# A change to a kernel

A Trainium2 kernel in Tile. Each change is traced through the code before it is run; then its result is given, and at the end why.

## The inputs

From the reference program:

~~~python
D_MODEL = 1024
BATCH = 1
SEQ = 128
DEPTH = 2
DEC_BATCH = 1
DEC_SEQ = 512
PAST_LEN = 128
GRID_W = 64
POS_BASE = 10000.0
EPS = 1e-6
N_MOD = 9
D_FF = 2816
N_HEADS_A = 16
HEAD_DIM_A = 64
D_INNER_A = N_HEADS_A * HEAD_DIM_A
N_GROUPS_A = 2
D_STATE = 128
CONV_A = 5
SSD_CHUNK = 128
D_XBC = D_INNER_A + 2 * N_GROUPS_A * D_STATE
POOL_WINDOWS = (2, 4, 8, 16)
N_POOL_GROUPS = len(POOL_WINDOWS)
POOL_GROUP_DIM = 128
D_POOL = N_POOL_GROUPS * POOL_GROUP_DIM
D_IN_EVEN = D_INNER_A + D_XBC + 2 * N_HEADS_A + D_POOL
D_OUT_EVEN = D_INNER_A + D_POOL
N_HEADS_C = 8
MLP_CHUNK = 128
D_C = 1024
HEAD_DIM_C = D_C // N_HEADS_C
D_D = 1024
CONV_D = 31
D_IN_ODD = 2 * D_C + 2 * D_D
D_OUT_ODD = D_C + D_D
N_EVEN = (DEPTH + 1) // 2
N_ODD = DEPTH // 2
kernel_name = 'hybrid_ssd_pool_gmlp_conformer_diffusion_step'
_first_inputs = setup_inputs
_narrow_inputs = setup_inputs
~~~

The reference program's inputs, by name, type and shape:

~~~text
x_prompt: float32 [1, 128, 1024]
x_sample: float32 [1, 512, 1024]
c: float32 [1, 1024]
state_ssd: float32 [1, 1, 2, 16, 64, 128]
c_ctx: float32 [1024]
w_mod: float32 [2, 1024, 9216]
b_mod: float32 [2, 9216]
norm_g: float32 [2, 3, 1024]
ffn_w_gate: float32 [2, 2, 1024, 2816]
ffn_w_up: float32 [2, 2, 1024, 2816]
ffn_w_down: float32 [2, 2, 2816, 1024]
ev_w_in: float32 [1, 1024, 3104]
ev_conv_w: float32 [1, 5, 1536]
ev_conv_b: float32 [1, 1536]
ev_dt_bias: float32 [1, 2, 16]
ev_a_log: float32 [1, 2, 16]
ev_d_skip: float32 [1, 16]
ev_ssd_norm_g: float32 [1, 1024]
ev_pool_w: float32 [1, 4, 128, 128]
ev_pool_scale: float32 [1, 512]
ev_w_out: float32 [1, 1536, 1024]
od_w_in: float32 [1, 1024, 4096]
od_v_ln_g: float32 [1, 1024]
od_v_ln_b: float32 [1, 1024]
od_sp_w: float32 [1, 8, 128, 128]
od_sp_b: float32 [1, 8, 128]
od_dw_w: float32 [1, 31, 1024]
od_dw_b: float32 [1, 1024]
od_cn_g: float32 [1, 1024]
od_cn_b: float32 [1, 1024]
od_w_out: float32 [1, 2048, 1024]
final_norm_g: float32 [1024]
~~~

## The kernel

This version passes the check below. Parts that the changes do not touch are left out, as marked.

~~~python
from contextlib import ExitStack
import numpy as np
import concourse.bass as bass
import concourse.bacc as bacc
import concourse.tile as tile
from concourse import mybir
from concourse.bass_utils import run_bass_kernel_spmd
F32 = mybir.dt.float32
F32R = mybir.dt.float32r
AF = mybir.ActivationFunctionType
ALU = mybir.AluOpType
PSUM = bass.MemoryType.PSUM
P = 128
D = 1024
KC = 8
T = 640
TH = 320
NP_TOK = 128
NCH = 5
DFF = 2816
NJ = 22
DEPTH = 2
# ... lines 23 to 31 stand in the diff
CONV_A = 5
CONV_D = 31
A, B = 0, 1
SL = (slice(0, TH), slice(TH, T))
SEGS = (((0, 128, 1), (128, 320, 0)), ((320, 640, 0),))
CV = {}
_o = 0
for _n, _w in (("b_mod", 2 * 72), ("norm_g", 2 * 3 * 8), ("final_g", 8), ("ev_cw", 5 * 12), ("ev_cb", 12),
               ("ssd_g", 8), ("pool_s", 4), ("dskip", 8), ("dw_w", 31 * 8), ("dw_b", 8), ("cn_g", 8),
               ("cn_b", 8), ("vln_g", 8), ("vln_b", 8)):
# ... lines 42 to 44 left out
def build(tc, ap):
    nc = tc.nc
    V, S, TE, G = nc.vector, nc.scalar, nc.tensor, nc.gpsimd
    ctx = ExitStack()
    with ctx:
        ctx.enter_context(tc.manual_schedule(engines={mybir.EngineType.PE}))
        cpool = ctx.enter_context(tc.tile_pool(name="consts", bufs=1))
        wpool = ctx.enter_context(tc.tile_pool(name="weights", bufs=1))
        spool = ctx.enter_context(tc.tile_pool(name="slabs", bufs=24))
        tpool = ctx.enter_context(tc.tile_pool(name="temps", bufs=8))
        pspool = ctx.enter_context(tc.tile_pool(name="psum", bufs=8, space=PSUM))
        state = {"pool": None, "ctx": None, "raw": None}
        uid = [0]
        def nm(p):
            uid[0] += 1
            return f"{p}_{uid[0]}"
# ... lines 61 to 73 stand in the diff
            return tpool.tile([P, cols], dt, tag="t", name=nm("tmp"))
        def psum(cols=512):
            return pspool.tile([P, cols], F32, tag="ps", name=nm("ps"))
        cv = cpool.tile([P, NCV], F32, name="cv")
        cst = cpool.tile([P, 3, P], F32, name="cst")
# ... lines 79 to 84 stand in the diff
        G.memset(ones_1, 1.0)
        G.memset(eps_t, EPS)
        def cvc(name, i):
            o = CV[name] + i
            return cv[:, o:o + 1]
        units = {}
        plan = []
        def add_unit(key, src, n, m):
            units[key] = (src, n, m)
            plan.append(key)
        for L in range(DEPTH):
            def ffn_units(f):
                for gi, (j0, j1) in enumerate(GROUPS):
# ... lines 98 to 111 left out
            else:
# ... lines 113 to 115 left out
                for q in range(2):
                    for kp in range(4):
                        add_unit(("ov", q, kp), ap["wov"][q, kp], 2, 512)
                for j in range(8):
                    add_unit(("ou", j), ap["woi"][j], 8, 128)
                for m in range(8):
                    add_unit(("ooc", m), ap["woo"][m, :, 0:8 * P], 8, 128)
                for m in range(8):
                    add_unit(("ood", m), ap["woo"][m, :, 8 * P:16 * P], 8, 128)
            ffn_units(1)
        loaded = {}
        wpos = [0]
# ... lines 128 to 141 stand in the diff
                wpos[0] += 1
        index = {k: i for i, k in enumerate(plan)}
        def W(key):
            prefetch(index[key] + LOOK)
            return loaded[key]
        mst = {}
        def open_mod():
            mst["ctx"] = ExitStack()
            mst["pool"] = mst["ctx"].enter_context(tc.tile_pool(name=nm("modw"), bufs=1, side="right",
                                                                reuse_waits="tile"))
            mst["crow"] = [mst["pool"].tile([P, D], F32, tag=f"crow{i}", name=nm("crow")) for i in range(2)]
            for i, t in enumerate(mst["crow"]):
                nc.scalar.dma_start(out=t, in_=ap["cc"][i].partition_broadcast(P))
                S.activation(out=t, in_=t, func=AF.Silu)
        def close_mod():
            mst["ctx"].close()
        def mod_items():
            for L in range(DEPTH):
                for idxs in ((0, 1), (2,), (3, 4), (5,), (6, 7), (8,)):
                    if L == 0 and idxs == (0, 1):
                        continue
                    for c in range(KC):
                        for idx in idxs:
                            yield L, idx, c
# ... lines 166 to 172 stand in the diff
                V.tensor_tensor_reduce(out=junk, in0=w, in1=mst["crow"][cond], scale=1.0,
                                       scalar=cvc("b_mod", L * 72 + idx * KC + c), op0=ALU.mult, op1=ALU.add,
                                       accum_out=mod[:, L, idx, c, cond:cond + 1])
            m = mod[:, L, idx, c, :]
            if idx in (1, 4, 7):
                V.tensor_scalar(out=m, in0=m, scalar1=1.0, scalar2=cvc("norm_g", (L * 3 + idx // 3) * 8 + c),
                                op0=ALU.add, op1=ALU.mult)
            elif idx in (2, 8):
                V.tensor_scalar(out=m, in0=m, scalar1=0.5, scalar2=None, op0=ALU.mult)
            done.add((L, idx, c))
        def pump(n):
            for _ in range(n):
                it = next(items, None)
# ... lines 186 to 194 left out
        acc = [None, None]
        def stats(H, src):
            sq = tmp()
            S.activation(out=sq, in_=src, func=AF.Square)
            if acc[H] is None:
                acc[H] = sq
            else:
                V.tensor_add(acc[H], acc[H], sq)
        def finish(H):
            ps = psum()
            TE.matmul(ps[:, :TH], lhsT=ones_d, rhs=acc[H], start=True, stop=True)
            rs = tmp()
            S.activation(out=rs, in_=ps[:, :TH], func=AF.Sqrt, bias=eps_t)
            V.reciprocal(rs, rs)
            acc[H] = None
            return rs
# ... lines 211 to 213 left out
        def apply_mod(H, c, rs, L, isc, ish, hnh, hnl):
            t = tmp()
            o = SL[H].start
            for (a, b, cond) in SEGS[H]:
                V.scalar_tensor_tensor(out=t[:, a - o:b - o], in0=x[c][:, a:b], scalar=mcol(L, isc, c, cond),
                                       in1=rs[:, a - o:b - o], op0=ALU.mult, op1=ALU.mult)
                S.activation(out=hnh[c][:, a:b], in_=t[:, a - o:b - o], func=AF.Identity,
                             bias=mcol(L, ish, c, cond))
                V.scalar_tensor_tensor(out=hnl[c][:, a:b], in0=t[:, a - o:b - o], scalar=mcol(L, ish, c, cond),
                                       in1=hnh[c][:, a:b], op0=ALU.add, op1=ALU.subtract)
        def mm3(ps, wh, wl, xh, xl, start, stop):
            TE.matmul(ps, lhsT=wh, rhs=xh, start=start, stop=False)
            TE.matmul(ps, lhsT=wh, rhs=xl, start=False, stop=False)
            TE.matmul(ps, lhsT=wl, rhs=xh, start=False, stop=stop)
        def run_units(H, keys, hnh, hnl, kouter=False, mid=None):
            pss = []
            ws = []
            for key in keys:
                ws.append(W(key))
                pss.append(psum())
# ... lines 234 to 240 stand in the diff
                        one(i, k)
                    if mid and k in mid:
                        mid[k]()
            else:
                for i in range(len(keys)):
                    for k in range(8):
                        one(i, k)
            return pss
        def x_update(H, m, ps, L, gidx):
            o = SL[H].start
            for (a, b, cond) in SEGS[H]:
                V.scalar_tensor_tensor(out=x[m][:, a:b], in0=ps[:, a - o:b - o], scalar=mcol(L, gidx, m, cond),
                                       in1=x[m][:, a:b], op0=ALU.mult, op1=ALU.add)
        def out_task(H, m, key, sh, sl, L, gidx, last):
            wh, wl = W(key)
# ... lines 256 to 262 stand in the diff
        def out_phase(keys, sh, sl, L, gidx, last, nxt=None, lag=3):
            if not last:
                for m in range(8):
                    for H in (A, B):
                        out_task(H, m, keys[m], sh, sl, L, gidx, False)
                return None
            seq = []
            for i in range(8 + lag):
                if i < 8:
                    seq.append((A, i))
                if i >= lag:
                    seq.append((B, i - lag))
# ... lines 275 to 300 stand in the diff
        def startup(keys):
            sctx = ExitStack()
            sp = sctx.enter_context(tc.tile_pool(name="startup", bufs=1, side="right"))
            ccol = sp.tile([P, 2 * KC], F32, name="ccol")
            nc.scalar.dma_start(out=ccol, in_=ap["ccol"])
# ... lines 306 to 333 left out
            def block(b):
# ... lines 335 to 343 left out
                for q in range(4):
                    TE.matmul(pt[:, 2 * q:2 * q + 2], lhsT=r[:, q * P:(q + 1) * P], rhs=msel, start=True, stop=True)
                for q in range(2):
                    c = 2 * b + q
                    V.tensor_scalar(out=mod[:, 0, 0, c, :], in0=pt[:, 2 * q:2 * q + 2], scalar1=cvc("b_mod", c),
                                    scalar2=None, op0=ALU.add)
                    m = mod[:, 0, 1, c, :]
                    V.tensor_scalar(out=m, in0=pt[:, 4 + 2 * q:6 + 2 * q], scalar1=cvc("b_mod", KC + c), scalar2=1.0,
                                    op0=ALU.add, op1=ALU.add)
                    V.tensor_scalar(out=m, in0=m, scalar1=cvc("norm_g", c), scalar2=None, op0=ALU.mult)
            rs = {}
            rs[A] = finish(A)
            rs[B] = finish(B)
            hnh = [slab(F32R) for _ in range(KC)]
            hnl = [slab(F32R) for _ in range(KC)]
            ws = [W(k) for k in keys]
            pss = {H: [psum() for _ in keys] for H in (A, B)}
            for b in range(4):
                block(b)
                for c in (2 * b, 2 * b + 1):
                    for H in (A, B):
                        apply_mod(H, c, rs[H], 0, 1, 0, hnh, hnl)
# ... lines 366 to 372 stand in the diff
        def ffn(L, f, prev):
            isc, ish, ig = (1, 0, 2) if f == 0 else (7, 6, 8)
            keys = [[("g", L, f, j), ("u", L, f, j)] for j in range(NJ)]
            hh, hl = {}, {}
            def post(H, j, pg, pu):
                if j not in hh:
                    hh[j] = slab(F32R, "p")
                    hl[j] = slab(F32R, "p")
                sg = tmp()
                S.activation(out=sg, in_=pg[:, :TH], func=AF.Silu)
                V.tensor_mul(sg, sg, pu[:, :TH])
# ... lines 384 to 390 stand in the diff
                for H in (A, B):
                    pu, = run_units(H, keys[1][1:], hnh, hnl)
# ... lines 393 to 399 stand in the diff
                post(A, 1, pa[2], pa[3])
                pb = run_units(B, keys[0] + keys[1], hnh, hnl, kouter=True)
                post(B, 0, pb[0], pb[1])
                post(B, 1, pb[2], pb[3])
            for gi, (j0, j1) in enumerate(GROUPS):
                for j in range(max(j0, 2), j1):
                    for H in (A, B):
                        pg, pu = run_units(H, keys[j], hnh, hnl)
                        post(H, j, pg, pu)
                    pump(3 if (L, f) == (0, 0) else 2)
                if gi < len(GROUPS) - 1:
# ... lines 411 to 413 left out
            def last(nxt):
                j0, j1 = GROUPS[-1]
                out_phase([("d", L, f, len(GROUPS) - 1, m) for m in range(8)], [hh[j] for j in range(j0, j1)],
                          [hl[j] for j in range(j0, j1)], L, ig, True, nxt)
            return last
        def c5(t):
            return t.rearrange("p (c t) -> p c t", t=P)
        def psum5():
            return ((psum(), 0, 3), (psum(), 3, 5))
        def ps5_at(ps, c, rows=slice(0, P)):
            t, c0, _ = ps[0] if c < 3 else ps[1]
            return t[rows, (c - c0) * P:(c - c0 + 1) * P]
        def even(prev):
            first = [("ei", "dt"), ("ei", 0), ("ei", 1), ("ei", 2)]
# ... lines 428 to 434 stand in the diff
            def pad_tile(n, zeros):
                t = ph.tile([P, n], F32, tag="s", name=nm("pad"))
                for a, b in zeros:
                    G.memset(t[:, a:b], 0.0)
                return t
            def fill(H, ps, pad, p0, s0):
                o = SL[H].start
                for (a, b, cond) in SEGS[H]:
                    d = a + p0 if cond == 1 else a - P + s0
                    S.copy(pad[:, d:d + b - a], ps[:, a - o:b - o])
# ... lines 445 to 448 left out
            def conv_post(H, u, ps):
# ... lines 450 to 454 left out
                pad = pads.pop(u)
                ci = u + 8 if u < 4 else u - 4
                ac = ph.tile([P, 642], F32, tag="s", name=nm("cacc"))
# ... lines 458 to 471 left out
            def pool_post(H, u, ps):
# ... lines 473 to 478 left out
                pad = pads.pop(u)
                cur = pad
                lo, hi = 0, 664
                sh = 1
                for step in range(g + 1):
                    nx = ph.tile([P, 664], F32, tag="s", name=nm("pl"))
                    if step == 0:
                        V.tensor_add(nx[:, 1:664], pad[:, 0:663], pad[:, 1:664])
                        lo, hi = 1, 664
                    else:
                        V.tensor_add(nx[:, lo + sh:hi - sh], cur[:, lo:hi - 2 * sh], cur[:, lo + 2 * sh:hi])
                        lo, hi = lo + sh, hi - sh
# ... lines 491 to 498 left out
            def pool_mm(g):
                yph[g] = slab(F32R)
                ypl[g] = slab(F32R)
                for H in (A, B):
                    ps = psum()
                    TE.matmul(ps[:, :TH], lhsT=poolw[:, g, :], rhs=pooled[g][:, SL[H]], start=True, stop=True)
                    t = tmp()
                    S.activation(out=t, in_=ps[:, :TH], func=AF.Copy, scale=cvc("pool_s", g))
                    split(t, yph[g][:, SL[H]], ypl[g][:, SL[H]])
# ... lines 508 to 522 left out
            wst = big("wst", [P, NCH, 32])
# ... lines 524 to 526 left out
            def dt_chain():
                ps = psum()
                pv = ps[:, :160].rearrange("p (c h) -> p c h", h=32)
# ... lines 530 to 534 left out
                bias = hrow[:, 0:1, :].to_broadcast([P, NCH, 32])
# ... lines 536 to 548 left out
            def cum_chain():
# ... lines 550 to 558 left out
                pv = pc[:, :160].rearrange("p (c h) -> p c h", h=32)
# ... lines 560 to 580 left out
            def b_chain(g):
                ps = psum5()
                for c in range(NCH):
                    TE.matmul(ps5_at(ps, c), lhsT=bc[g][:, c * P:(c + 1) * P], rhs=ident, start=True, stop=True)
                btok[g] = slab(F32, "p")
                for t, c0, c1 in ps:
                    S.copy(btok[g][:, c0 * P:c1 * P], t[:, :(c1 - c0) * P])
            def score_chain(g):
                ps = psum5()
                for c in range(NCH):
                    TE.matmul(ps5_at(ps, c), lhsT=bc[g][:, c * P:(c + 1) * P], rhs=bc[2 + g][:, c * P:(c + 1) * P],
                              start=True, stop=True)
                sle[g], sge[g] = slab(F32, "p"), slab(F32, "p")
                for t, c0, c1 in ps:
                    n = c1 - c0
                    for dst, tri in ((sle[g], tri_le), (sge[g], tri_ge)):
                        V.tensor_mul(c5(dst)[:, c0:c1, :], c5(t[:, :n * P]),
                                     tri[:, None, :].to_broadcast([P, n, P]))
            dt_post(A, pa[0])
            for i in range(3):
                conv_post(A, i, pa[1 + i])
            pb = run_units(B, first, hnh, hnl, kouter=True)
            dt_post(B, pb[0])
# ... lines 604 to 610 stand in the diff
                    conv_post(H, u, ps)
                if u in side:
                    side[u]()
            def z_task(H, j):
                def f():
                    ps, = run_units(H, [("ei", 12 + j)], hnh, hnl)
                    if H == A:
                        z[j] = slab(F32, "p")
                    S.activation(out=z[j][:, SL[H]], in_=ps[:, :TH], func=AF.Silu)
                return f
            def pool_task(H, g):
                def f():
                    ps, = run_units(H, [("ei", 20 + g)], hnh, hnl)
                    pool_post(H, 20 + g, ps)
                return f
            fillers = [z_task(H, j) for j in range(8) for H in (A, B)]
            fillers += [pool_task(H, g) for g in range(4) for H in (A, B)]
            def fill_one():
                if fillers:
                    fillers.pop(0)()
            xt, hf, hb, yps = {}, {}, {}, {}
            def tr_part(j):
                hf[j], hb[j] = slab(F32, "p"), slab(F32, "p")
                nc.sync.dma_start(out=hf[j][:, P:2 * P], in_=ap["st"][0, :, j * P:(j + 1) * P])
                nc.sync.dma_start(out=hb[j][:, 4 * P:5 * P], in_=ap["st"][1, :, j * P:(j + 1) * P])
                ps = psum5()
                for c in range(NCH):
                    TE.matmul(ps5_at(ps, c), lhsT=xs[j][:, c * P:(c + 1) * P], rhs=ident, start=True, stop=True)
                xt[j] = slab(F32, "p")
                for t, c0, c1 in ps:
                    S.copy(xt[j][:, c0 * P:c1 * P], t[:, :(c1 - c0) * P])
            def st_part(j):
                g = j // 4
                pst = []
                for d, cs in ((0, (0, 1, 2, 3)), (1, (0, 2, 3, 4))):
                    xw = slab(F32, "p")
                    w = wst[:, :, 16 * d + 2 * j:16 * d + 2 * j + 2]
                    V.tensor_mul(xw.rearrange("p (c h q) -> p c h q", c=NCH, h=2),
                                 xt[j].rearrange("p (c h q) -> p c h q", c=NCH, h=2),
                                 w[:, :, :, None].to_broadcast([P, NCH, 2, 64]))
                    p = psum()
                    for i, c in enumerate(cs):
                        TE.matmul(p[:, i * P:(i + 1) * P], lhsT=btok[g][:, c * P:(c + 1) * P],
                                  rhs=xw[:, c * P:(c + 1) * P], start=True, stop=True)
                    pst.append(p)
                fin = ph.tile([P, 2, P], F32, tag="fin", name=nm("fin"), bufs=1)
                for d in range(2):
                    S.copy(fin[:, d, :], pst[d][:, 0:P])
                nc.sync.dma_start(out=ap["ns"][:, :, j * P:(j + 1) * P].rearrange("d n q -> n d q"), in_=fin)
                for i in range(3):
                    for e in range(2):
# ... lines 662 to 664 left out
                        V.scalar_tensor_tensor(out=c5(hf[j])[:, c + 1, q], in0=c5(hf[j])[:, c, q],
# ... lines 666 to 672 left out
            def head_part(h):
# ... lines 674 to 693 left out
                for c in range(NCH):
                    S.activation(out=c5(Gm)[:, c, :], in_=c5(sge[g])[:, c, :], func=AF.Copy,
                                 scale=dt[:, c, 16 + h:17 + h])
# ... lines 697 to 701 left out
            def y_part(j):
                yp = psum5()
                for c in range(NCH):
                    for w in range(3 if c > 0 else 1):
                        for e in range(2):
                            q = slice(e * 64, e * 64 + 64)
                            Gm, ctf, ctb = heads[2 * j + e]
                            l, r = ((xt[j], Gm), (hf[j], ctf), (hb[j], ctb))[w]
                            TE.matmul(ps5_at(yp, c, q), lhsT=c5(l)[:, c, q], rhs=c5(r)[:, c, :],
                                      start=(w == 0), stop=(w == 2 or c == 0))
                for t, c0, c1 in yp:
                    sl = slice(c0 * P, c1 * P)
                    V.scalar_tensor_tensor(out=xs[j][:, sl], in0=xs[j][:, sl], scalar=cvc("dskip", j),
                                           in1=t[:, :(c1 - c0) * P], op0=ALU.mult, op1=ALU.add)
                    V.tensor_mul(z[j][:, sl], z[j][:, sl], xs[j][:, sl])
                for H in (A, B):
                    stats(H, z[j][:, SL[H]])
            tr_part(0)
            fill_one()
            st_part(0)
            head_part(0)
            fill_one()
            for j in range(8):
                head_part(2 * j + 1)
                fill_one()
                if j < 7:
                    tr_part(j + 1)
                if j == 3:
                    b_chain(1)
                fill_one()
                if j < 7:
                    st_part(j + 1)
                    if j == 3:
                        score_chain(1)
                    head_part(2 * j + 2)
                y_part(j)
            while len(fillers) > 2:
                fill_one()
            rs_y = [finish(A), finish(B)]
            for g in range(3):
                pool_mm(g)
            while fillers:
                fill_one()
            pool_mm(3)
            eop_tasks = [(H, m) for m in range(8) for H in (A, B)]
            for H, m in eop_tasks:
                out_task(H, m, eop[m], [yph[g] for g in range(4)], [ypl[g] for g in range(4)], 0, 5, False)
            yah, yal = [], []
            for j in range(8):
                yah.append(slab(F32R, "p"))
                yal.append(slab(F32R, "p"))
            for H in (A, B):
                for j in range(8):
                    t = tmp()
                    V.scalar_tensor_tensor(out=t, in0=z[j][:, SL[H]], scalar=cvc("ssd_g", j), in1=rs_y[H],
                                           op0=ALU.mult, op1=ALU.mult)
                    split(t, yah[j][:, SL[H]], yal[j][:, SL[H]])
            def last(nxt):
                out_phase([("eoa", m) for m in range(8)], yah, yal, 0, 5, True, nxt)
            return last
        def odd(prev):
            first = [("oga", 0), ("ogg", 0), ("oga", 1), ("ogg", 1)]
# ... lines 764 to 807 stand in the diff
                    for a, b in ((0, 15), (143, 158), (670, 685)):
                        G.memset(t[:, a:b], 0.0)
                    pads[j] = t
                sg = tmp()
                S.activation(out=sg, in_=pgg[:, :TH], func=AF.Sigmoid)
                o = SL[H].start
# ... lines 814 to 821 stand in the diff
            glu_post(B, 0, pb[0], pb[1])
            glu_post(B, 1, pb[2], pb[3])
# ... lines 824 to 831 stand in the diff
                          start=True, stop=True)
                for h in range(4 * hh, 4 * hh + 4):
                    V.scalar_tensor_tensor(out=spb[:, h, :], in0=ps[:, (h % 4) * P:(h % 4 + 1) * P],
                                           scalar=cvc("vln_b", h), in1=spb[:, h, :], op0=ALU.mult, op1=ALU.add)
            for q in range(2):
                pv = [psum() for _ in range(NCH)]
                for kp in range(4):
                    wh, wl = W(("ov", q, kp))
                    for kk in range(2):
# ... lines 841 to 856 stand in the diff
                V.tensor_scalar(out=vbig[:, c, :], in0=vbig[:, c, :], scalar1=vmv[:, c, 0:1], scalar2=vrs[:, c, :],
# ... lines 858 to 917 stand in the diff
        pv = ffn(0, 0, None)
        pv = even(pv)
        pv = ffn(0, 1, pv)
# ... lines 921 to 934 stand in the diff
    return np.ascontiguousarray(a.reshape(-1, P).T)
def constants():
    f = np.float32
    eye = np.eye(P, dtype=f)
# ... lines 939 to 942 left out
    quarter = D // 4
    freqs = np.exp((f(-np.log(10000.0)) * np.arange(quarter, dtype=f) / f(quarter)).astype(f)).astype(f)
    ar = np.arange(8, dtype=f)[:, None] * freqs
    ac = np.arange(GRID_W, dtype=f)[:, None] * freqs
# ... lines 947 to 951 left out
    for gi, win in enumerate(POOL_WINDOWS):
        for o, n in ((0, NP_TOK), (NP_TOK, T - NP_TOK)):
            t = np.arange(n)
            lo = np.clip(t - win // 2, 0, n)
            hi = np.clip(t - win // 2 + win, 0, n)
# ... lines 957 to 961 left out
    return dict(cst=cst, sel=sel, msel=msel, posr=posr, posc=posc, pinv=pinv)
def layout(i):
# ... lines 964 to 966 left out
    xt = np.concatenate([i["x_prompt"][0], i["x_sample"][0]], axis=0).T
# ... lines 968 to 1014 left out
~~~

## The check

Each version is built for the chip and then run in the instruction-level simulator with its race detector on. The run must end, and the outputs must be finite and agree with the reference within bounds. A version can fail by a data race, a semaphore race, a deadlock, NaN or inf, wrong values, a read of memory that it has not written, or a refusal by the build. The simulator fills memory that was never written with NaN and refuses most reads of bytes that still belong to an earlier tile. Tile gives a tile its slot at its first write; tiles of one tag take their slots in the order in which the code first writes them, while other ready work may be reordered; a deadlock over slots is found when the kernel is built. The race detector takes semaphore waits and drains, with what follows from them, as order. Queue order serves between TensorE's matmuls and transposes, except in the row-tile case below; on another engine it does not order a compute instruction's write after an earlier compute instruction's read, whatever the distance. It also counts as data races, when nothing orders them, two engines on one PSUM bank and 32-partition quadrant, reads included; two matmuls from different row tiles of one tiling mode into one bank and quadrant; and two Pool instructions in which different Q7 cores both read or both write the same 16 partitions, the cores being counted from each operand's start partition. A wait on an engine's compute instruction covers its earlier compute instructions. Most reads of SBUF or PSUM bytes last written under another tensor's name are refused, padding included.

## Change 1, to the kernel above

~~~diff
--- before.py
+++ after.py
@@ -23,9 +23,14 @@
 NMOD = 9
 NH = 16
 EPS = 1e-6
-WB = 11
+WB = 9
+S_UNITS = 5
+DB = 8
 RB = 3
 PE_TAPS = 4
+CONV_LATE = 3000
+SV_LAG = 3
+LN_AT = 11
 GRID_W = 64
 GROUPS = ((0, 8), (8, 15), (15, 22))
 POOL_WINDOWS = (2, 4, 8, 16)
@@ -61,13 +66,17 @@
         def slab(dt=F32, where="s", cols=T):
             pool = spool if where == "s" else state["pool"]
             return pool.tile([P, cols], dt, tag="s", name=nm("slab"))
-        def open_phase(bufs, raw=False):
+        yclose = []
+        def open_phase(bufs, rb):
             state["ctx"] = ExitStack()
             state["pool"] = state["ctx"].enter_context(tc.tile_pool(name=nm("phase"), bufs=bufs, reuse_waits="tile"))
-            state["raw"] = state["pool"] if raw else None
+            state["raw"] = state["pool"]
+            state["rb"] = rb
         def close_phase():
             if state["ctx"] is not None:
                 state["ctx"].close()
+                while yclose:
+                    yclose.pop().close()
                 state["ctx"] = None
                 state["raw"] = None
         def tmp(cols=TH, dt=F32):
@@ -79,6 +88,7 @@
         ident, tri_le, tri_ge = cst[:, 0, :], cst[:, 1, :], cst[:, 2, :]
         ones_d = cpool.tile([P, P], F32, name="ones_d")
         ones_1 = cpool.tile([P, P], F32, name="ones_1")
+        dummy = cpool.tile([P, 1], F32, name="dummy")
         eps_t = cpool.tile([P, 1], F32, name="eps_t")
         mod = cpool.tile([P, DEPTH, NMOD, KC, 2], F32, name="mod")
         G.memset(ones_d, 1.0 / D)
@@ -128,14 +138,28 @@
         LOOK = 2
         def load_unit(key):
             src, n, m = units[key]
-            rp, rtag, rb = (wpool, "w", WB) if state["raw"] is None else (state["raw"], "raw", RB)
+            rp, rtag, rb = (wpool, "w", WB) if state["raw"] is None else (state["raw"], "raw", state["rb"])
             raw = rp.tile([P, n, m], F32, tag=rtag, name=nm("wr"), bufs=rb)
             nc.sync.dma_start(out=raw, in_=src.rearrange("p (n m) -> p n m", m=m))
-            hi = wpool.tile([P, n, m], F32R, tag="w", name=nm("wh"), bufs=WB)
-            lo = wpool.tile([P, n, m], F32R, tag="w", name=nm("wl"), bufs=WB)
-            S.copy(hi, raw)
-            V.tensor_sub(lo, raw, hi)
-            loaded[key] = (hi, lo)
+            kind = key[0]
+            if kind == "d" and not (key[3] == len(GROUPS) - 1 and key[4] < S_UNITS):
+                pool, kw, step = state["pool"], dict(tag="wd", bufs=DB), n
+            elif kind in ("d", "eoa", "ood"):
+                pool, kw, step = (spool if key[-1] < S_UNITS else state["pool"]), dict(tag="s"), 4
+            elif kind in ("eop", "ooc"):
+                pool, kw, step = state["pool"], dict(tag="s"), 4
+            else:
+                pool, kw, step = wpool, dict(tag="w", bufs=WB), n
+            his, los = [], []
+            for k0 in range(0, n, step):
+                k1 = min(n, k0 + step)
+                hi = pool.tile([P, k1 - k0, m], F32R, name=nm("wh"), **kw)
+                lo = pool.tile([P, k1 - k0, m], F32R, name=nm("wl"), **kw)
+                S.copy(hi, raw[:, k0:k1, :])
+                V.tensor_sub(lo, raw[:, k0:k1, :], hi)
+                his += [hi[:, i, :] for i in range(k1 - k0)]
+                los += [lo[:, i, :] for i in range(k1 - k0)]
+            loaded[key] = (his, los)
         def prefetch(i):
             while wpos[0] < len(plan) and wpos[0] <= i:
                 load_unit(plan[wpos[0]])
@@ -166,7 +190,7 @@
         items = mod_items()
         done = set()
         def mod_item(L, idx, c):
-            w = mst["pool"].tile([P, D], F32, tag="wm", name=nm("wm"), bufs=2)
+            w = state["raw"].tile([P, D], F32, tag="raw", name=nm("wm"), bufs=state["rb"])
             nc.sync.dma_start(out=w, in_=ap["wm"][L, idx * KC + c])
             for cond in range(2):
                 junk = mst["pool"].tile([P, D], mybir.dt.bfloat16, tag="junk", name=nm("junk"), bufs=1)
@@ -234,7 +258,7 @@
             def one(i, k):
                 wh, wl = ws[i]
                 m = units[keys[i]][2]
-                mm3(pss[i][:m, :TH], wh[:, k, :], wl[:, k, :], hnh[k][:, SL[H]], hnl[k][:, SL[H]], k == 0, k == 7)
+                mm3(pss[i][:m, :TH], wh[k], wl[k], hnh[k][:, SL[H]], hnl[k][:, SL[H]], k == 0, k == 7)
             if kouter:
                 for k in range(8):
                     for i in range(len(keys)):
@@ -256,7 +280,7 @@
             n = len(sh)
             ps = psum()
             for k in range(n):
-                mm3(ps[:, :TH], wh[:, k, :], wl[:, k, :], sh[k][:, SL[H]], sl[k][:, SL[H]], k == 0, k == n - 1)
+                mm3(ps[:, :TH], wh[k], wl[k], sh[k][:, SL[H]], sl[k][:, SL[H]], k == 0, k == n - 1)
             x_update(H, m, ps, L, gidx)
             if last:
                 stats(H, x[m][:, SL[H]])
@@ -275,26 +299,30 @@
             ra = None
             for (H, m) in seq:
                 out_task(H, m, keys[m], sh, sl, L, gidx, True)
+                if H == A and m == 5:
+                    S.activation(out=dummy, in_=acc[A][:, 0:1], func=AF.Sqrt)
                 if H == B and m == 8 - lag:
                     ra = finish(A)
+                    if nxt:
+                        nxt(A, ra, range(0, 2))
             if nxt:
-                nxt(A, ra)
+                nxt(A, ra, range(2, KC))
         def boundary(first_keys, L, isc, ish, prev):
             need_mod(L, isc)
             need_mod(L, ish)
             hnh = [None] * KC
             hnl = [None] * KC
-            def nxt(H, rs):
-                if H == A:
+            def nxt(H, rs, cs):
+                if cs[0] == 0 and H == A:
                     prefetch(index[first_keys[-1]])
                     for c in range(KC):
                         hnh[c] = slab(F32R)
                         hnl[c] = slab(F32R)
-                for c in range(KC):
+                for c in cs:
                     apply_mod(H, c, rs, L, isc, ish, hnh, hnl)
             prev(nxt)
             def mid():
-                nxt(B, finish(B))
+                nxt(B, finish(B), range(KC))
             pa = run_units(A, first_keys, hnh, hnl, kouter=True, mid={1: mid})
             close_phase()
             return hnh, hnl, pa
@@ -366,7 +394,7 @@
                 for c in (2 * b, 2 * b + 1):
                     for H in (A, B):
                         for (wh, wl), ps in zip(ws, pss[H]):
-                            mm3(ps[:, :TH], wh[:, c, :], wl[:, c, :], hnh[c][:, SL[H]], hnl[c][:, SL[H]],
+                            mm3(ps[:, :TH], wh[c], wl[c], hnh[c][:, SL[H]], hnl[c][:, SL[H]],
                                 c == 0, c == 7)
             sctx.close()
             return hnh, hnl, pss
@@ -384,7 +412,7 @@
                 split(sg, hh[j][:, SL[H]], hl[j][:, SL[H]])
             if prev is None:
                 hnh, hnl, pss = startup(keys[0] + keys[1][:1])
-                open_phase(16, raw=True)
+                open_phase(16, RB)
                 open_mod()
                 for H in (A, B):
                     post(H, 0, pss[H][0], pss[H][1])
@@ -393,7 +421,7 @@
                     post(H, 1, pss[H][2], pu)
             else:
                 hnh, hnl, pa = boundary(keys[0] + keys[1], L, isc, ish, prev)
-                open_phase(16, raw=True)
+                open_phase(16, RB)
                 if (L, f) == (0, 1):
                     open_mod()
                 post(A, 0, pa[0], pa[1])
@@ -428,7 +456,7 @@
             hnh, hnl, pa = boundary(first, 0, 4, 3, prev)
             need_mod(0, 8)
             close_mod()
-            open_phase(29)
+            open_phase(30, 2)
             ph = state["pool"]
             def big(name, shape, dt=F32):
                 return ph.tile(shape, dt, tag=name, name=nm(name), bufs=1)
@@ -604,7 +632,7 @@
             for i in range(3):
                 conv_post(B, i, pb[1 + i])
             eop = [("eop", m) for m in range(8)]
-            side = {3: dt_chain, 5: cum_chain, 7: lambda: b_chain(0), 9: lambda: score_chain(0)}
+            side = {3: dt_chain, 7: cum_chain, 8: lambda: b_chain(0), 10: lambda: score_chain(0)}
             for u in range(3, 12):
                 for H in (A, B):
                     ps, = run_units(H, [("ei", u)], hnh, hnl)
@@ -764,44 +792,42 @@
             hnh, hnl, pa = boundary(first, 1, 4, 3, prev)
             pump(1000)
             close_mod()
-            open_phase(20)
+            open_phase(18, 3)
             ph = state["pool"]
-            def big(name, shape, dt=F32):
-                return ph.tile(shape, dt, tag=name, name=nm(name), bufs=1)
-            vbig = big("vbig", [P, NCH, D])
-            spw = big("spw", [P, 8, P])
-            spb = big("spb", [P, 8, P])
-            vst = big("vst", [P, NCH, 2, 6])
-            vmv = big("vmv", [P, NCH, 2])
+            vctx = ExitStack()
+            vp = vctx.enter_context(tc.tile_pool(name="vpool", bufs=1, side="right", reuse_waits="tile"))
+            vbig = vp.tile([P, NCH, D], F32, name="vbig")
+            spw = vp.tile([P, 8, P], F32, name="spw")
+            spb = vp.tile([P, 8, P], F32, name="spb")
+            vst = vp.tile([P, NCH, 2, 6], F32, name="vst")
+            vmv = vp.tile([P, NCH, 2], F32, name="vmv")
+            vrs = vp.tile([P, NCH, 1], F32, name="vrs")
             nc.scalar.dma_start(out=spw, in_=ap["spw"].rearrange("p (h t) -> p h t", t=P))
             nc.scalar.dma_start(out=spb, in_=ap["spb"][0].rearrange("(h t) -> h t", t=P).partition_broadcast(P))
             pads = {}
             co = {}
-            bg = []
-            def conv_steps(j):
+            def conv(j):
                 pad = pads.pop(j)
+                dg = ph.tile([P, PE_TAPS, P], F32, tag="s", name=nm("diag"))
+                for i in range(PE_TAPS):
+                    S.activation(out=dg[:, i, :], in_=ident, func=AF.Copy, scale=cvc("dw_w", i * 8 + j))
                 ac = ph.tile([P, 655], F32, tag="s", name=nm("cacc"))
-                V.tensor_scalar(out=ac, in0=pad[:, 0:655], scalar1=cvc("dw_w", j), scalar2=cvc("dw_b", j),
-                                op0=ALU.mult, op1=ALU.add)
-                yield
-                for i in range(1, CONV_D - 1):
-                    V.scalar_tensor_tensor(out=ac, in0=pad[:, i:i + 655], scalar=cvc("dw_w", i * 8 + j), in1=ac,
-                                           op0=ALU.mult, op1=ALU.add)
-                    yield
-                co[j] = slab(F32, "p")
-                i = CONV_D - 1
-                for a, b, d in ((0, 128, 0), (128, 640, 15)):
-                    V.scalar_tensor_tensor(out=co[j][:, a:b], in0=pad[:, a + d + i:b + d + i],
-                                           scalar=cvc("dw_w", i * 8 + j), in1=ac[:, a + d:b + d],
-                                           op0=ALU.mult, op1=ALU.add)
-                yield
-            def bgrun(n):
-                while n > 0 and bg:
-                    try:
-                        next(bg[0])
-                        n -= 1
-                    except StopIteration:
-                        bg.pop(0)
+                for q0, q1 in ((0, 328), (328, 655)):
+                    ps = psum()
+                    for i in range(PE_TAPS):
+                        TE.matmul(ps[:, :q1 - q0], lhsT=dg[:, i, :], rhs=pad[:, i + q0:i + q1],
+                                  start=(i == 0), stop=(i == PE_TAPS - 1))
+                    S.activation(out=ac[:, q0:q1], in_=ps[:, :q1 - q0], func=AF.Identity, bias=cvc("dw_b", j))
+                with tc.high_priority(offset=-CONV_LATE):
+                    for i in range(PE_TAPS, CONV_D - 1):
+                        V.scalar_tensor_tensor(out=ac, in0=pad[:, i:i + 655], scalar=cvc("dw_w", i * 8 + j), in1=ac,
+                                               op0=ALU.mult, op1=ALU.add)
+                    co[j] = slab(F32, "p")
+                    i = CONV_D - 1
+                    for a, b, d in ((0, 128, 0), (128, 640, 15)):
+                        V.scalar_tensor_tensor(out=co[j][:, a:b], in0=pad[:, a + d + i:b + d + i],
+                                               scalar=cvc("dw_w", i * 8 + j), in1=ac[:, a + d:b + d],
+                                               op0=ALU.mult, op1=ALU.add)
             def glu_post(H, j, pga, pgg):
                 if H == A:
                     t = ph.tile([P, 685], F32, tag="s", name=nm("pad"))
@@ -814,8 +840,6 @@
                 for (a, b, cond) in SEGS[H]:
                     d = a + 15 if cond == 1 else a + 30
                     V.tensor_mul(pads[j][:, d:d + b - a], sg[:, a - o:b - o], pga[:, a - o:b - o])
-                if H == B:
-                    bg.append(conv_steps(j))
             glu_post(A, 0, pa[0], pa[1])
             glu_post(A, 1, pa[2], pa[3])
             pb = run_units(B, first, hnh, hnl, kouter=True)
@@ -824,8 +848,9 @@
             for j in range(2, 8):
                 for H in (A, B):
                     pga, pgg = run_units(H, [("oga", j), ("ogg", j)], hnh, hnl)
+                    if H == A:
+                        conv(j - 2)
                     glu_post(H, j, pga, pgg)
-                    bgrun(7)
             for hh in range(2):
                 ps = psum()
                 TE.matmul(ps[:, :512], lhsT=ones_1, rhs=spw[:, 4 * hh:4 * hh + 4, :].rearrange("p h t -> p (h t)"),
@@ -841,16 +866,16 @@
                         k = 2 * kp + kk
                         for c in range(NCH):
                             tk = slice(c * P, (c + 1) * P)
-                            TE.matmul(pv[c], lhsT=hnh[k][:, tk], rhs=wh[:, kk, :], start=(k == 0), stop=False)
-                            TE.matmul(pv[c], lhsT=hnh[k][:, tk], rhs=wl[:, kk, :], start=False, stop=False)
-                            TE.matmul(pv[c], lhsT=hnl[k][:, tk], rhs=wh[:, kk, :], start=False, stop=(k == 7))
-                    bgrun(7)
+                            TE.matmul(pv[c], lhsT=hnh[k][:, tk], rhs=wh[kk], start=(k == 0), stop=False)
+                            TE.matmul(pv[c], lhsT=hnh[k][:, tk], rhs=wl[kk], start=False, stop=False)
+                            TE.matmul(pv[c], lhsT=hnl[k][:, tk], rhs=wh[kk], start=False, stop=(k == 7))
+                    if q == 0 and kp in (0, 2):
+                        conv(6 + kp // 2)
                 for c in range(NCH):
                     S.activation(out=vbig[:, c, q * 512:(q + 1) * 512], in_=pv[c], func=AF.Gelu_apprx_tanh)
                     V.bn_stats(vst[:, c, q, :], vbig[:, c, q * 512:(q + 1) * 512])
             for c in range(NCH):
                 V.bn_aggr(vmv[:, c, :], vst[:, c, :, :])
-            vrs = big("vrs", [P, NCH, 1])
             S.activation(out=vrs, in_=vmv[:, :, 1:2], func=AF.Sqrt, bias=eps_t)
             V.reciprocal(vrs, vrs)
             for c in range(NCH):
@@ -858,60 +883,68 @@
                                 op0=ALU.subtract, op1=ALU.mult)
             yc = {}
             ych, ycl = [], []
-            prev_u = None
-            def sv(j, us):
+            def sv(j):
                 ps = psum5()
                 for c in range(NCH):
                     TE.matmul(ps5_at(ps, c), lhsT=vbig[:, c, j * P:(j + 1) * P], rhs=spw[:, j, :], start=True, stop=True)
-                yc[j] = slab(F32, "p")
+                u = yc[j]
                 for t, c0, c1 in ps:
                     n = c1 - c0
-                    V.scalar_tensor_tensor(out=c5(yc[j])[:, c0:c1, :], in0=c5(t[:, :n * P]), scalar=cvc("vln_g", j),
+                    w = tmp(n * P) if n * P <= TH else slab(F32, "p")[:, :n * P]
+                    V.scalar_tensor_tensor(out=c5(w), in0=c5(t[:, :n * P]), scalar=cvc("vln_g", j),
                                            in1=spb[:, j:j + 1, :].to_broadcast([P, n, P]), op0=ALU.mult, op1=ALU.add)
-                for H in (A, B):
-                    V.tensor_mul(yc[j][:, SL[H]], yc[j][:, SL[H]], us[H])
+                    V.tensor_mul(u[:, c0 * P:c1 * P], u[:, c0 * P:c1 * P], w)
             for j in range(8):
-                us = []
                 for H in (A, B):
                     pu, = run_units(H, [("ou", j)], hnh, hnl)
-                    u = tmp()
-                    S.activation(out=u, in_=pu[:, :TH], func=AF.Gelu_apprx_tanh)
-                    us.append(u)
-                    bgrun(4)
-                if prev_u is not None:
-                    sv(*prev_u)
-                prev_u = (j, us)
-            sv(*prev_u)
+                    if H == A:
+                        yc[j] = slab(F32, "p")
+                    S.activation(out=yc[j][:, SL[H]], in_=pu[:, :TH], func=AF.Gelu_apprx_tanh)
+                if j >= SV_LAG:
+                    sv(j - SV_LAG)
+            for j in range(8 - SV_LAG, 8):
+                sv(j)
             for j in range(8):
                 ych.append(slab(F32R))
                 ycl.append(slab(F32R))
                 split(yc[j], ych[j], ycl[j])
-            for m in range(8):
-                for H in (A, B):
-                    out_task(H, m, ("ooc", m), ych, ycl, 1, 5, False)
-                    bgrun(5)
-            bgrun(1000)
+            vctx.close()
+            yctx = ExitStack()
+            yp = yctx.enter_context(tc.tile_pool(name="ypool", bufs=10, side="right", reuse_waits="tile"))
             ydh, ydl = [], []
             for j in range(8):
-                ydh.append(slab(F32R))
-                ydl.append(slab(F32R))
-            for H in (A, B):
-                s1 = tmp()
-                V.tensor_add(s1, co[0][:, SL[H]], co[1][:, SL[H]])
-                for j in range(2, 8):
-                    V.tensor_add(s1, s1, co[j][:, SL[H]])
-                ps = psum()
-                TE.matmul(ps[:, :TH], lhsT=ones_d, rhs=s1, start=True, stop=True)
+                ydh.append(yp.tile([P, T], F32R, tag="s", name=nm("ydh")))
+                ydl.append(slab(F32R, "p") if j >= 2 else yp.tile([P, T], F32R, tag="s", name=nm("ydl")))
+            pm, pq = {}, {}
+            def ln_sum(H, js):
+                if js[0] == 0:
+                    pm[H] = psum()
+                for j in js:
+                    TE.matmul(pm[H][:, :TH], lhsT=ones_d, rhs=co[j][:, SL[H]], start=(j == 0), stop=(j == 7))
+            def ln_sq(H):
+                pq[H] = psum()
                 for j in range(8):
-                    V.tensor_sub(co[j][:, SL[H]], co[j][:, SL[H]], ps[:, :TH])
-                    stats(H, co[j][:, SL[H]])
-                rs = finish(H)
+                    V.tensor_sub(co[j][:, SL[H]], co[j][:, SL[H]], pm[H][:, :TH])
+                    sq = tmp()
+                    S.activation(out=sq, in_=co[j][:, SL[H]], func=AF.Square)
+                    TE.matmul(pq[H][:, :TH], lhsT=ones_d, rhs=sq, start=(j == 0), stop=(j == 7))
+            def ln_out(H):
+                rs = tmp()
+                S.activation(out=rs, in_=pq[H][:, :TH], func=AF.Sqrt, bias=eps_t)
+                V.reciprocal(rs, rs)
                 for j in range(8):
                     t = tmp()
                     V.scalar_tensor_tensor(out=t, in0=co[j][:, SL[H]], scalar=cvc("cn_g", j), in1=rs,
                                            op0=ALU.mult, op1=ALU.mult)
                     S.activation(out=t, in_=t, func=AF.Silu, bias=cvc("cn_b", j))
                     split(t, ydh[j][:, SL[H]], ydl[j][:, SL[H]])
+            steps = {LN_AT: lambda: (ln_sum(A, range(8)), ln_sum(B, range(8))),
+                     LN_AT + 2: lambda: (ln_sq(A), ln_out(A)), LN_AT + 4: lambda: (ln_sq(B), ln_out(B))}
+            for i in range(16):
+                if i in steps:
+                    steps[i]()
+                out_task((A, B)[i % 2], i // 2, ("ooc", i // 2), ych, ycl, 1, 5, False)
+            yclose.append(yctx)
             def last(nxt):
                 out_phase([("ood", m) for m in range(8)], ydh, ydl, 1, 5, True, nxt)
             return last
@@ -921,14 +954,14 @@
         pv = ffn(1, 0, pv)
         pv = odd(pv)
         pv = ffn(1, 1, pv)
-        def final(H, rs):
-            for c in range(KC):
+        def final(H, rs, cs):
+            for c in cs:
                 t = tmp()
                 V.scalar_tensor_tensor(out=t, in0=x[c][:, SL[H]], scalar=cvc("final_g", c), in1=rs,
                                        op0=ALU.mult, op1=ALU.mult)
                 nc.sync.dma_start(out=ap["yT"][:, c, SL[H]], in_=t)
         pv(final)
-        final(B, finish(B))
+        final(B, finish(B), range(KC))
         close_phase()
 def chunk_cols(a):
     a = np.asarray(a)
~~~

### Trace

1. The hunks in order.
- Constants: `WB` 11→9; new `S_UNITS=5`, `DB=8`, `CONV_LATE`, `SV_LAG=3`, `LN_AT=11`.
- `open_phase(bufs, rb)`: raw weights always go to the phase pool; `yclose` pools close in `close_phase`.
- New `dummy` [P,1].
- `load_unit`: hi/lo go to tag `wd` (8 slots), tag `s` (spool or phase, 4-row pieces) or tag `w`; it returns lists.
- `mod_item`: `w` moves to tag `raw` of `state["raw"]`.
- `one`, `out_task`, `startup`: list indexing.
- `out_phase`/`boundary`: dummy Sqrt; `nxt` split into c 0-1 and c 2-7.
- Phases: ffn (16, 3), even (30, 2), odd (18, 3); `side` keys moved.
- `odd`: `vpool`, four taps on TensorE, `sv` in place on `yc`, `ypool`, layer norm by matmul inside the `ooc` loop.
- `final` takes `cs`.

2. Is `state["raw"]` ever None in `mod_item`? `boundary` calls `need_mod` before `close_phase()`, with the earlier phase open. In `even`, `need_mod(0, 8)` stands after `boundary` and before `open_phase(30, 2)`; in `odd`, `pump(1000)` stands in the same place. Any item still pending there would call `.tile` on None. Items: layer 0 has 8+16+8+16+8 = 56, layer 1 has 72, total 128.
- ffn(0,0) pumps 3 for j=2..21, 60 items. (0,8) ends at item 56, so `need_mod(0, 8)` has nothing left.
- ffn(0,1) and ffn(1,0) pump 40 each: 60+40+40 = 140 ≥ 128, so `pump(1000)` meets `next(items, None)` empty.
- The `need_mod(1, ...)` calls run inside open phases. The count closes this.

3. Does a weight tile outlive its phase pool? In ffn, last-group units with m<5 go to spool, and all others go to `wd` in the phase pool. Their readers are in `last`, which runs inside the next `boundary` before `close_phase()`. Lookahead (`LOOK = 2`) across the boundary fetches g/u, ei or oga keys, whose hi/lo go to `wpool`. `run_units` collects all `W(key)` before `close_phase()`; the raw tile's readers are written at load time. No `d`, `eop` or `ooc` key lies within two places after a first-key list, as far as the printed plan shows.

4. Tag `w` at 9 slots. At a boundary four first keys need 8 slots. `W` of the last two keys prefetches two more units: the hi takes slot 9 and the lo needs a release. The first four units are released only after the B pass (`pb = run_units(B, ...)`).
- That lo is a VectorE `tensor_sub` written before `mid`, and `mid` writes B's `apply_mod` on VectorE, which the B pass needs.
- In the old code the lookahead held 12 tiles against 11 slots, so the same stall arose and passed. The lo has no slot until a release, and other ready work may be reordered past it.
- The B `apply_mod` writes tags `t` and `s` (spool), not `w`, so tag order does not hold it behind the stalled tile. The phase's raw slot is another matter: it stays held, and the new phase's tiles reuse those bytes under `reuse_waits="tile"`. With two units stalled instead of one, `post` tiles may wait until the B pass ends, but the B matmuls do not need `post(A)` except through PSUM: pa 4 + pb 4 = 8 banks, with `finish(B)` released. This just fits.

5. Spool, 24 slots, at the end of ffn. The old hnh/hnl (16) die after j=21. d units m=0..4 take 2 pieces × 2 = 4 tiles each (7 rows: 4+3), 20 in all. With lag 3, the order is A0 A1 A2 A3 B0 A4 B1 A5 B2 A6 B3 A7 B4 B5, then `nxt(A, ra, range(0,2))`. Units 0-4 are dead after B4, so the 16 new slabs find room. During j=21, x (8) and hnh/hnl (16) hold all 24 slots, so the lookahead's tiles wait until hnh/hnl are released. `wd` for m=5,6,7 needs 6 of 8.

6. Odd phase, tag `s`, 18 slots, in write order.
- pad0, pad1. At j=2: dg0, ac0, co0, pad2, and so on. After each conv only co remains. Before conv(6), co0-5, pad6 and pad7 are live, 8 slots; the peak is about 12.
- `sv`: yc0-7 plus co0-7 = 16. `n*P` = 384 > 320 takes a phase slab, 17; the second piece (256) takes `tmp`. This fits.
- During `ou` 6 and 7 the lookahead loads ooc0 and ooc1, 4 tiles each, into the same tag. Order: at j=6, `W(ou6)` prefetches ooc0 before `yc[6]` is written. Live then: co 8 + yc0-5 6 = 14, and ooc0 brings 18.

7. Can `yc[6]` get a slot? It is the 19th live tile of tag `s`. The candidates for release:
- co0-7 are last read in `ln_out`, far later.
- yc0-5 are last read by `split(yc[j], ych[j], ycl[j])`. yc0-2 have had `sv` written at j=3,4,5, so their splits can run once spool has room: x and hnh/hnl hold all 24 slots, and ych/ycl 0-2 need 6 of the 16 that hnh/hnl free after ou7's B matmuls. `split` runs off TensorE, so it may be reordered.
So the stall resolves; the count continues with yc0-2 released.
- Live 15 after releases; yc6 → 16; sv(3) w transient 17; split 3 takes two more spool slots; yc3 is freed → 15.
- j=7: ooc1 → 19? Live: co 8, yc4-6 3, ooc0 4 = 15, and ooc1 needs 4 with only 3 free. The fourth tile needs a release.
- yc4 needs sv(4), whose w slab is written after ooc1 and yc7 in the same tag, so it cannot come first. yc5 and yc6 need later `sv` calls too. ooc0 is released only by `out_task` matmuls that read all of ych. co waits on `ln_*` matmuls, later in the manually scheduled TensorE order, and `ln_out` writes ydl slabs later in the tag.

8. Does ooc really follow ou directly? The printed plan has `("ou", j)` for 8 units, then `("ooc", m)` with n=8. `W(("ou",7))` calls `prefetch(index+2)`, reaching ooc1. `step` 4 gives two hi and two lo tiles per unit. The 19 stands: 8 + 3 + 4 + 4 against `open_phase(18, 3)`. All eight co are written before the yc tiles in tag order, whatever `CONV_LATE` does. Even ignoring tag order for w, splitting yc4 needs two more spool slots, which free only after ou7's B matmuls; those reuse `hnh`, need no phase slot, but yc7 and w4 still sit behind ooc1's last lo in tag order, and sv(4) needs w4.

9. Remaining places. `dummy` reads `acc[A]`, written by `stats`. `dg` [P,4,128] and the pad reads up to 3+655 stay within 685. During `ov`, five pv banks plus conv's two make 7. The even phase with 30 slots depends on lines left out.

10. Weighing. Steps 2-5 close. Steps 7-8 give a cycle: ooc1's fourth tile waits for a slot, every holder waits on a tile written later in the same tag. It holds on every schedule, and slot deadlocks are found at build. The expected result is a deadlock.

Verdict before the run: it deadlocks (chance of passing: 17 in 100).

### Result

The version deadlocked.

~~~text
DeadlockException: Deadlock detected!
Tile wr_2926_20633 (needed by I-20634, InstDMACopy from kernel.py::143) is waiting for a slot of tag 'raw' of pool 'phase_2631' (bufs=3); all of that tag's slots are held by wr_2856_20340, wr_2912_20507, wr_2919_20570.
Tile wl_2860_20347 (needed by I-20349, InstTensorTensor from kernel.py::159) is waiting for a slot of tag 's' of pool 'phase_2631' (bufs=18); all of that tag's slots are held by slab_2654_18521, slab_2672_18691, slab_2690_18861, slab_2708_19031, slab_2726_19201, slab_2744_19371, slab_2764_19532, slab_2775_19651, slab_2828_20151, slab_2838_20223, slab_2850_20299, wh_2845_20266, wh_2847_20270, wh_2857_20342, wh_2859_20346, wl_2846_20267, wl_2848_20271, wl_2858_20343.
If the tiles on a line above must be live at the same time, raise bufs= for their tag or give some of them another tag.
  line 1041, in kernel: with tile.TileContext(nc) as tc:
~~~

## Trying a fix

Steps 7 and 8 found this. `wl_2860_20347` is `ooc` unit 1's last lo. The 18 holders are eight `co`, three `yc`, four tiles of unit 0 and three of unit 1; the `raw` line follows from it. Routing `ooc` into tag `s` needs a slot elsewhere: tag `w` has nine.

~~~diff
--- before.py
+++ after.py
@@ -147,5 +147,5 @@
             elif kind in ("d", "eoa", "ood"):
                 pool, kw, step = (spool if key[-1] < S_UNITS else state["pool"]), dict(tag="s"), 4
-            elif kind in ("eop", "ooc"):
+            elif kind == "eop":
                 pool, kw, step = state["pool"], dict(tag="s"), 4
             else:
~~~

Three `ou`/`ooc` units in flight take 6 tiles of tag `w`, or 8 beside one unit awaiting release, against 9. Tag `s` then peaks near 17 (8 `co`, 8 `yc`, one `w` slab), and later at 6 `ydl` plus 12 tiles of `ood` 5 to 7, exactly 18. No space is added. The risk is a fault hidden until now: a race around `ypool`, or the last `ffn` boundary. These keep the odds moderate. Chance of passing: 66 in 100.

The patched version passed the check.

The run confirms that nine slots of tag `w` carry the `ooc` units and that 18 slots of tag `s` then suffice; the patched version was not run on a chip. The patch cures the fault. It gives up one part of the change, the `ooc` weights in four-row pieces in the phase pool. `eop` keeps that route in the even phase, which passed with 30 slots.

## Why change 1 failed

The deciding rule is Tile's: tiles of one tag are first written in the order in which the code writes them. yc4 is freed by `split`, after `sv(4)`, whose `w` slab stands behind ooc1's last lo in tag `s`. Before the change `ooc` weights took tag `w` of `wpool`, so no activation slot waited behind a prefetched weight.

On a chip. The build stops while the instructions are being ordered, so no program exists and nothing reaches a chip.

The trace in hindsight. Step 7 decided it: 8 co, yc4-6 and ooc0 make 15, and ooc1 needs 4 with 3 free. Step 8 confirmed the plan order from printed lines.

Step 6 is false at "17" and "This fits" for the failing version: it leaves out the eight ooc tiles, and the need at `sv(4)` is 21. With `ooc` in tag `w`, as in the patched version, its count holds.

Steps 2, 3 and 5 rested partly on left-out lines (`need_mod`, the ffn plan order). The patched version keeps `WB = 9`, the pump counts and the 24 spool slots, and it passed.

Step 1 overstates with "always": in `startup` no phase is open, `state["raw"]` is None, and the raw weights go to `wpool` tag `w`. Step 3's "Their readers are in `last`" holds only for the last group's `d` units, since `last` passes only those keys.

To carry over. When a change moves prefetched weights into a tag shared with long-lived activations, count the live tiles at each prefetch point, including lookahead units times their pieces. Continue the count up to the first release that needs no later tile of that tag.
